# A change to a kernel

A Trainium2 kernel in Tile. Each change is traced through the code before it is run; then its result is given, and at the end why.

## The inputs

From the reference program:

~~~python
D_MODEL = 1024
BATCH = 1
SEQ = 512
DEPTH = 2
MLA_HEADS = 8
MLA_NOPE = 64
MLA_ROPE = 32
MLA_V = 64
MLA_Q_RANK = 256
MLA_KV_RANK = 128
ROPE_BASE = 10000.0
Q_BLOCK = 128
POS_MAX_OFFSET = 4096
MLSTM_HEADS = 4
MLSTM_DH = 64
MLSTM_CHUNK = 64
M_INIT = -1e30
SSD_HEADS = 4
SSD_HEADDIM = 64
SSD_GROUPS = 2
SSD_HPG = SSD_HEADS // SSD_GROUPS
SSD_STATE = 128
SSD_CONV = 5
SSD_CHUNK = 128
MLA_OUT = MLA_HEADS * MLA_V
MLSTM_W = MLSTM_HEADS * MLSTM_DH
SSD_INNER = SSD_HEADS * SSD_HEADDIM
MIX_WIDTH = MLA_OUT + MLSTM_W + SSD_INNER
SSD_CONV_DIM = SSD_INNER + 2 * SSD_GROUPS * SSD_STATE
IN_SIZES = (MLA_Q_RANK, MLA_KV_RANK, MLA_ROPE,
            MLSTM_W, MLSTM_W, MLSTM_W, MLSTM_W, 4 * MLSTM_HEADS,
            SSD_INNER, SSD_CONV_DIM, 2 * SSD_HEADS)
IN_WIDTH = sum(IN_SIZES)
N_GROUPS = 4
EXPERTS_PER_GROUP = 4
N_EXPERTS = N_GROUPS * EXPERTS_PER_GROUP
TOP_K = 2
D_EXPERT = 256
DEEPNORM_ALPHA = (2 * DEPTH) ** 0.25
DEEPNORM_BETA = (8 * DEPTH) ** -0.25
def setup_inputs(seed=0):
    out = dict(first_inputs(seed))
    for name, value in second_inputs(seed + 1).items():
        if name != "x":
            out[name + "_2"] = value
    return out
def setup_inputs(seed=0):
    import zlib
    import numpy as np
    out = dict(_drawn_inputs(seed))
    spreads = {}
    factors = {'mla_q_norm': 8.0,
     'mla_kv_norm': 8.0,
     'mlstm_norm': 6.533,
     'ssd_conv_b': 3.964,
     'ssd_d': 8.0,
     'ssd_norm': 4.462,
     'router_group_b': 5.733,
     'router_expert_b': 7.81}
    for name, (base, spread) in spreads.items():
        noise = np.random.default_rng([zlib.crc32(name.encode()), seed]).standard_normal(out[name].shape)
        drawn = base * np.exp(spread * noise) if base else spread * noise
        out[name] = __import__('jax').numpy.asarray(drawn.astype(out[name].dtype))
    for name, factor in factors.items():
        out[name] = (out[name] * factor).astype(out[name].dtype)
    return out
~~~

## The kernel

This version passes the check below. Parts that the changes do not touch are left out, as marked.

~~~python
import math
from contextlib import ExitStack
import numpy as np
import concourse.bass as bass
import concourse.tile as tile
from concourse import mybir
from concourse._compat import with_exitstack
from concourse.masks import make_identity
F32 = mybir.dt.float32
F16 = mybir.dt.float16
BF16 = mybir.dt.bfloat16
I32 = mybir.dt.int32
AF = mybir.ActivationFunctionType
ALU = mybir.AluOpType
AX = mybir.AxisListType
PSUM = bass.MemoryType.PSUM
DRAM = bass.MemoryType.DRAM
P = 128
T = 512
NT = 4
D = 1024
KD = 8
DEPTH = 2
AS = 16.0
NEG = -1.0e30
ALPHA = (2 * DEPTH) ** 0.25
NEXP = 16
CAP = 128
def pow2(fan_in):
    return float(2 ** round(math.log2(8.0 * math.sqrt(fan_in))))
WS_IN = pow2(1024)
WS_UQ = pow2(256)
WS_UKV = pow2(128)
# ... lines 34 to 39 stand in the diff
        self.tap = tap or (lambda *a: None)
        p = lambda name, bufs, **k: ctx.enter_context(self.pool(name, bufs, **k))
        self.cst = p("cst", 1)
        self.wst = p("wst", 2)
        self.wsp = p("wsp", 4)
        self.xtp = p("xtp", 1)
        self.sm = p("sm", 2)
        self.ps = p("ps", 1, space=PSUM)
        self.drg = p("drg", 1, space=DRAM)
        self.xT = self.xT_tiles(self.xtp, "xT")
        self.xn = "xn"
        self.consts()
    def pool(self, name, bufs=1, **k):
        return self.tc.tile_pool(name=name, bufs=bufs, reuse_waits="tile", **k)
    def acc(self, name="acc", tag=None):
        self.turn = not getattr(self, "turn", False)
        return self.ps.tile([P, 512], F32, tag=tag or ("acc" if self.turn else "acm"), name=name, bufs=2)
    def pss(self, name="pss"):
        return self.ps.tile([P, 512], F32, tag="s", name=name, bufs=2)
    def psx(self, name="psx"):
        return self.ps.tile([P, 512], F32, tag="acm", name=name, bufs=2)
    def pso(self, name="pso", dt=F32, n=512):
        return self.ps.tile([P, n], dt, tag="o", name=name, bufs=2)
    def consts(self):
# ... lines 64 to 71 left out
        nc.gpsimd.iota(rel, pattern=[[1, P]], base=0, channel_multiplier=-1,
# ... lines 73 to 81 left out
        sel = c.tile([8, 8], F16, name="sel0")
        nc.vector.tensor_scalar(sel, rel[:8, :8], 0.0, 256.0, op0=ALU.is_equal, op1=ALU.mult)
        self.sel = c.tile([8, 8, P], F16, name="sel")
        nc.vector.tensor_copy(self.sel, sel.unsqueeze(2).to_broadcast([8, 8, P]))
    def wstage(self, src, n, pool):
        st = pool.tile([P, 2048], F32, tag="wst", name="wst", bufs=2)
        self.nc.sync.dma_start(st[:, :n], src)
        return st
    def wsplit(self, st, n, scale, pool):
# ... lines 91 to 93 left out
        for a in range(0, n, 1024):
            b = min(n, a + 1024)
            nc.scalar.activation(wh[:, a:b], st[:, a:b], AF.Copy, scale=scale)
            nc.vector.scalar_tensor_tensor(wl[:, a:b], st[:, a:b], scale, wh[:, a:b],
                                           op0=ALU.mult, op1=ALU.subtract)
        return wh, wl
    def wload(self, src, n, scale):
        return self.wsplit(self.wstage(src, n, self.wst), n, scale, self.wsp)
    def split(self, hi, lo, src, scale=1.0):
        nc = self.nc
        self.last_act = nc.scalar.activation(hi, src, AF.Copy, scale=scale)
        nc.vector.scalar_tensor_tensor(lo, src, scale, hi, op0=ALU.mult, op1=ALU.subtract)
# ... lines 106 to 110 left out
    def rsqrt(self, name, a, n):
# ... lines 112 to 119 left out
        for _ in range(3):
# ... lines 121 to 127 left out
    def xT_tiles(self, pool, tag):
        return [pool.tile([P, KD, T], F16, tag=tag + i, name=tag + i) for i in "hl"]
    def xT_tile(self, src, t, dst, scale):
        nc = self.nc
        ts = slice(t * P, (t + 1) * P)
        for g in range(2):
            ps = self.pso("xT")
            for k in range(4):
                c = (4 * g + k) * P
                nc.tensor.transpose(ps[:, k * P:(k + 1) * P], src[:, c:c + P], self.idf)
            self.split(dst[0][:, 4 * g:4 * g + 4, ts], dst[1][:, 4 * g:4 * g + 4, ts],
                       ps.rearrange("p (k t) -> p k t", k=4), scale)
    def layernorm(self, x, src, u, g, b):
        nc = self.nc
        st = self.sm.tile([P, 2, 6], F32, name="ln_st")
        mv = self.sm.tile([P, 2], F32, name="ln_mv")
        for h in range(2):
            nc.vector.bn_stats(st[:, h, :], src[h])
        nc.vector.bn_aggr(mv, st.rearrange("p a b -> p (a b)"))
# ... lines 147 to 149 left out
        hs = [slice(h * 512, (h + 1) * 512) for h in range(2)]
        for h in range(2):
            nc.vector.scalar_tensor_tensor(x[:, hs[h]], src[h], mv[:, 0:1], g[:, hs[h]],
                                           op0=ALU.subtract, op1=ALU.mult)
        for h in range(2):
            nc.vector.scalar_tensor_tensor(x[:, hs[h]], x[:, hs[h]], rs, b[:, hs[h]], op0=ALU.mult, op1=ALU.add)
    def ln_rows(self, pool, ln, l, kind, u):
        g = self.load_row(pool, "lng", self.ap[ln + "_g"][l])
        b = self.load_row(pool, "lnb", self.ap[ln + "_b"][l])
        s = 1.0 if kind == "mix2" else AS
        if s * u != 1.0:
            self.nc.scalar.activation(g, g, AF.Copy, scale=s * u)
        if s != 1.0:
            self.nc.scalar.activation(b, b, AF.Copy, scale=s)
        return g, b
    def rms_x(self, pool, x, g):
        nc = self.nc
        xn = pool.tile([P, D], F32, tag=self.xn, name="xn", bufs=2)
        a = self.sm.tile([P, 1], F32, name="xn_a")
        nc.scalar.activation(xn, x, AF.Square, accum_out=a)
        nc.vector.tensor_scalar(a, a, 1.0 / D, 1e-6, op0=ALU.mult, op1=ALU.add)
# ... lines 171 to 173 left out
    def load_row(self, pool, name, ap, n=D):
        r = pool.tile([P, n], F32, tag=name, name=name)
        self.bcast_row(r, ap, n)
        return r
    def begin(self, kind, l):
        nx = {"kind": kind, "l": l}
        if kind != "out":
            nx["xT"] = self.xT
        if kind in ("moe", "mix2", "ffn2"):
# ... lines 183 to 188 stand in the diff
        if kind == "out":
            nc.sync.dma_start(self.out[0, t * P:(t + 1) * P, :], x)
            return
        if kind in ("mix2", "ffn2"):
            nc.scalar.dma_start(nx["res"][t * P:(t + 1) * P], x)
            self.xT_tile(self.rms_x(pool, x, g), t, nx["xT"], AS)
# ... lines 195 to 201 stand in the diff
                nc.scalar.activation(xa, x, AF.Copy, scale=ALPHA / AS)
            nc.gpsimd.tensor_tensor(xr[:, 1, :], x, xr[:, 0, :], op=ALU.subtract)
            nc.sync.dma_start(nx["rows"][t * P:(t + 1) * P, :], xr.rearrange("p a d -> p (a d)"))
            nc.sync.dma_start(nx["res"][t * P:(t + 1) * P], xa)
    def norm_gain(self, nx, pool):
        if nx["kind"] == "mix2":
            return self.load_row(pool, "ngain", self.ap["attn_g"][nx["l"]])
# ... lines 209 to 211 left out
    def mix_part(self, pool, k, src):
        ps = self.pso("mixT")
        for t in range(NT):
            self.nc.tensor.transpose(ps[:, t * P:(t + 1) * P], src[:, t, :], self.idf)
        self.split(self.mT[0][:, k, :], self.mT[1][:, k, :], ps, AS)
    def proj_out(self, l, key, cur, nx, ln=None):
        nc, tc = self.nc, self.tc
        with self.pool("po", 1) as po:
            m = self.mT
            g = self.norm_gain(nx, po)
            u = 1.0 / (AS * WS_IN)
            ws = WS_IN
            if ln is not None:
                u, ws = ALPHA * u, ws / ALPHA
                lg, lb = self.ln_rows(po, ln, l, nx["kind"], u)
            ch = [[self.wload(self.ap[key][l, h, k], 2048, ws) + (4,) for k in range(2)] for h in range(2)]
            for t in range(NT):
                x = po.tile([P, D], F32, tag="px", name="px", bufs=2)
                if ln is not None:
                    ps = [self.tm_gemm(m[0], m[1], ch[h], 512, t, "gO", res=(cur["xT"], h))
                          for h in range(2)]
                    self.layernorm(x, ps, u, lg, lb)
                else:
                    nc.scalar.dma_start(x, cur["res"][t * P:(t + 1) * P])
# ... lines 236 to 240 left out
    def bcast_row(self, dst, src_ap, n):
        self.nc.gpsimd.dma_start(dst, bass.AP(tensor=src_ap.tensor, offset=src_ap.offset,
                                              ap=[[0, dst.shape[0]], [1, n]]))
    def rope1_tables(self):
# ... lines 245 to 251 left out
        with self.pool("rp", 1) as rp:
            pi = rp.tile([P, T], I32, name="pi")
            pos = self.ap["positions"]
            nc.gpsimd.dma_start(pi, bass.AP(tensor=pos.tensor, offset=pos.offset, ap=[[0, P], [1, T]]))
# ... lines 256 to 275 left out
            ps = self.pso("tabk")
# ... lines 277 to 279 left out
    def params1(self, l):
        nc, c = self.nc, self.p1
        pr = {}
        for name, n in (("gq", 2), ("gkv", 1), ("cw", 6 * 6)):
# ... lines 284 to 289 left out
    def tm_gemm(self, xh, xl, chunks, n, t, name, tag=None, res=None):
        ps = self.acc(name, tag)
        parts = [(wh, wl, k) for wh, wl, ks in chunks for k in range(ks)]
        for i, (wh, wl, k) in enumerate(parts):
            self.mm3(ps[:, :n], xh[:, i, t * P:(t + 1) * P], xl[:, i, t * P:(t + 1) * P],
                     wh[:, k * n:(k + 1) * n], wl[:, k * n:(k + 1) * n], i == 0, i == len(parts) - 1)
            if i == 0 and res is not None:
                rows, h = res
                for j in range(4):
                    c = slice(j * P, (j + 1) * P)
# ... lines 300 to 303 left out
    def fm_gemm(self, xh, xl, chunks, n, c0, m, name, tag=None):
        ps = self.acc(name, tag)
        k0, last = 0, sum(c[2] for c in chunks) - 1
        for wh, wl, ks in chunks:
            for k in range(ks):
                kk = k0 + k
                self.mm3(ps[:m, :], wh[:, k * n + c0:k * n + c0 + m], wl[:, k * n + c0:k * n + c0 + m],
                         xh[:, kk, :], xl[:, kk, :], kk == 0, kk == last)
            k0 += ks
        return ps
    def block1(self, l, cur):
        with ExitStack() as es:
            with self.pool("p1") as self.p1:
# ... lines 317 to 322 stand in the diff
    def mixer1(self, l, cur):
        p1 = self.p1
        pr = self.params1(l)
        xh, xl = cur["xT"]
        self.mT = self.xT_tiles(p1, "mT")
        u = 1.0 / (AS * WS_IN)
        def load(key, i, n):
            return [self.wload(self.ap[key][l, i, h] if i is not None else self.ap[key][l, h],
                               4 * n, WS_IN) + (4,) for h in range(2)]
        r = lambda name: self.pool(name, side="right")
        cA = load("wA", None, 472)
        with self.pool("la") as la:
            with r("qa") as self.qa:
                with r("gp") as self.gp:
# ... lines 337 to 339 left out
                    for t in range(NT):
                        ps = self.tm_gemm(xh, xl, cA, 472, t, "gA", "acc")
                        self.nc.scalar.activation(pa[:, t, :], ps[:, :472], AF.Copy, scale=u)
# ... lines 343 to 350 left out
            with r("qm") as qm, r("m1") as m1:
                with r("s1") as self.q1, r("s2") as s2:
                    sd = self.ssd_tiles()
                    for b in (2, 4, 0, 3, 5, 1):
                        self.ssd_conv(b, pr, xh, xl, cC, cD, sd, u)
                    self.ssd_gate(xh, xl, cC, sd, u)
# ... lines 357 to 361 left out
                ml = self.mlstm_proj(qm, pr, xh, xl, cE, cB, u)
# ... lines 363 to 373 left out
    def gates1(self, l, pr, pa):
# ... lines 375 to 384 left out
        nc.scalar.activation(e, e, AF.Exp, scale=-1.0)
# ... lines 386 to 414 left out
        for nm, src in (("rowL", mt), ("rowI", mi)):
            ps = self.pso(nm)
            for t in range(NT):
                nc.tensor.transpose(ps[:, t * P:(t + 1) * P], src[:, t, :], self.idf)
            r = self.gp.tile([P, T], F32, tag="g3" if nm == "rowL" else "g4", name=nm)
            nc.scalar.activation(r, ps, AF.Copy)
            rows.append(r)
        L, I = rows
# ... lines 423 to 432 left out
        nc.vector.tensor_tensor(ub, I, cs_, op=ALU.subtract)
# ... lines 434 to 442 left out
        fr, br = slice(0, 32), slice(64, 96)
# ... lines 444 to 484 left out
        ps = self.pso("decb")
# ... lines 486 to 492 left out
        for i, src in enumerate((ub, we, mm_)):
# ... lines 494 to 502 left out
    def mla_latents(self, la, pr, pa, ss):
# ... lines 504 to 525 left out
        for j in range(4):
            ps = self.psx("cT")
            for t in range(NT):
                src = kr[:, t, :] if j == 3 else pa[:, t, j * P:(j + 1) * P]
# ... lines 530 to 537 left out
    def mla(self, p1, l, lat):
# ... lines 539 to 548 left out
        scale = 96.0 ** -0.5
        HG = 2
# ... lines 551 to 555 left out
        def project(g):
            mx = p2.tile([P, NT, HG], F32, name="mx")
# ... lines 558 to 595 left out
        ps = self.pso("mxT")
# ... lines 597 to 638 left out
    def pv(self, out, terms):
        mm = self.nc.tensor.matmul
        for i, (p, b, v) in enumerate(terms):
            bs, first, last = slice(b * P, (b + 1) * P), i == 0, i == len(terms) - 1
# ... lines 643 to 659 left out
    def ssd_conv(self, b, pr, xh, xl, cC, cD, sd, u):
        nc, p1, p2 = self.nc, self.q1, self.p2
        cw = pr["cw"].rearrange("p (b k) -> p b k", b=6)
# ... lines 663 to 676 left out
        nc.scalar.activation(th, y, AF.Tanh, scale=0.5)
# ... lines 678 to 712 left out
        ps = self.pss("diag")
# ... lines 714 to 719 left out
    def ssd_core(self, s2, m1, g, pr, sd, u):
# ... lines 721 to 724 left out
        xg = xs[:, :, gc].rearrange("p t (e d) -> p t e d", e=2)
# ... lines 726 to 744 left out
        st = s2.tile([P, NT, 2, P], F32, tag="sst", name="sst", bufs=2)
# ... lines 746 to 757 left out
        ps = self.blocks(B, C)
# ... lines 759 to 782 left out
        for half in range(2):
            ps, c = self.psx("ssI"), 0
            for t in (2 * half, 2 * half + 1):
                a, b = self.DST[t]
                n = (b - a) * P
                nc.tensor.matmul(ps[:, c:c + n], C[:, t * P:(t + 1) * P],
                                 st[:, t, a:b].rearrange("p d n -> p (d n)"), start=True, stop=True)
# ... lines 790 to 808 left out
    def mlstm_proj(self, p1, pr, xh, xl, cE, cB, u):
# ... lines 810 to 812 left out
        for i in range(4):
            ps = self.fm_gemm(xh, xl, cE, 512, i * P, P, "gE", "acc")
            x = p1.tile([P, T], F32, name="ml%d" % i)
            nc.scalar.activation(x, ps, AF.Copy, scale=u if i < 2 else u / 8.0)
            (q if i < 2 else k).append(x)
            if i >= 2:
                pt = self.psx("mkT")
                for t in range(NT):
                    nc.tensor.transpose(pt[:, t * P:(t + 1) * P], x[:, t * P:(t + 1) * P], self.idf)
                nc.scalar.activation(kt[:, i - 2], pt.rearrange("p (t f) -> p t f", t=NT), AF.Copy)
# ... lines 823 to 827 left out
        for t in range(NT):
            ps = self.tm_gemm(xh, xl, cB, 512, t, "gvo", "acc")
            nc.scalar.activation(v[:, t, :, 0:64], ps[:, 0:256].rearrange("p (h d) -> p h d", h=4), AF.Copy, scale=u)
# ... lines 831 to 833 left out
    def mlstm_head(self, p1, h, mo, q, k, kt, v, og):
        nc, p2 = self.nc, self.p2
        i, r = h // 2, slice(64 * (h % 2), 64 * (h % 2) + 64)
        if h % 2 == 0:
# ... lines 838 to 841 left out
            for d_ in range(2):
                ts = slice(P * (1 - d_), P * (4 - d_))
# ... lines 844 to 846 left out
        for d_ in range(2):
            t3 = slice(d_, d_ + 3)
            nc.vector.tensor_tensor(vw[:, t3, d_], v[:, t3, h],
                                    self.wec[:, t3, 2 * d_, h:h + 1].to_broadcast([P, 3, 66]), op=ALU.mult)
        ps, c, U = self.psx("mlU"), 0, {}
# ... lines 852 to 859 left out
        for d_ in range(2):
            ts = (1, 2, 3) if d_ == 0 else (2, 1, 0)
            step = 1 if d_ == 0 else -1
            nc.scalar.activation(self.mst[r, ts[0], d_], U[ts[0] - step, d_], AF.Copy)
# ... lines 864 to 868 left out
        ps = self.blocks(k[i][r], q[i][r])
        for d_ in range(2):
            e = dk[:, d_].rearrange("p c i -> p (c i)")
            nc.vector.tensor_tensor(e, ps, e, op=ALU.mult)
            o = self.pso("lo")
            for t in range(NT):
                inter = self.DST[t][0] <= d_ < self.DST[t][1]
                c = slice(t * 66, t * 66 + 65)
# ... lines 877 to 886 left out
            if d_ == 0:
                hs = mo[:, :, 64 * (h % 2):64 * (h % 2) + 64]
                nc.vector.tensor_tensor(hs, o3[:, :, :64], den.to_broadcast([P, NT, 64]), op=ALU.mult)
            else:
                tmp = p2.tile([P, NT, 64], F32, tag="ltmp", name="ltmp", bufs=1)
                nc.vector.tensor_tensor(tmp, o3[:, :, :64], den.to_broadcast([P, NT, 64]), op=ALU.mult)
                nc.vector.tensor_tensor(hs, hs, tmp, op=ALU.add)
    def mlstm_norm(self, i, mo, og):
# ... lines 895 to 898 left out
        nc.vector.tensor_reduce(mu, m4, axis=AX.X, op=ALU.add)
# ... lines 900 to 907 left out
        rs = self.rsqrt("ml_rs", va, 2 * NT).rearrange("p (t e) -> p t e", t=NT)
        nc.vector.tensor_tensor(m4, m4, rs.unsqueeze(3).to_broadcast([P, NT, 2, 64]), op=ALU.mult)
        nc.vector.tensor_tensor(mo, mo, og[:, :, P * i:P * i + P], op=ALU.mult)
    def moe_consts(self):
        nc, c = self.nc, self.c1
        self.tri = c.tile([P, P], F16, name="tri")
# ... lines 914 to 921 stand in the diff
                       allow_small_or_imprecise_dtypes=True)
        self.rev4 = c.tile([P, 4], F32, name="rev4")
        nc.gpsimd.iota(self.rev4, pattern=[[-1, 4]], base=4, channel_multiplier=0,
                       allow_small_or_imprecise_dtypes=True)
    def first_max(self, mp, v, name):
        nc = self.nc
        n = v.shape[2]
        m = mp.tile([P, NT, n, 1], F32, name=name + "m")
        oh = mp.tile([P, NT, n, 4], F32, name=name + "o")
        k = mp.tile([P, NT, n, 1], F32, name=name + "k")
        fl = lambda x: x.rearrange("p t n e -> p (t n) e")
        rev = self.rev4.unsqueeze(1).to_broadcast([P, NT * n, 4])
        nc.vector.tensor_reduce(m, v, axis=AX.X, op=ALU.max)
        nc.vector.tensor_tensor(oh, v, m.to_broadcast([P, NT, n, 4]), op=ALU.is_equal)
        nc.vector.tensor_tensor(fl(oh), fl(oh), rev, op=ALU.mult)
        nc.vector.tensor_reduce(k, oh, axis=AX.X, op=ALU.max)
        nc.vector.tensor_tensor(fl(oh), fl(oh), fl(k).to_broadcast([P, NT * n, 4]), op=ALU.is_equal)
        return oh, m
    def moe(self, l, cur):
        nc, tc = self.nc, self.tc
        with ExitStack() as es:
            mp = es.enter_context(self.pool("mp", 1))
            m2 = es.enter_context(self.pool("m2", 2))
            xh, xl = cur["xT"]
            xr_d = cur["rows"]
            wr = mp.tile([P, KD, 20], F32, name="wr")
            nc.gpsimd.dma_start(wr, self.ap["w_r"][l])
            wrh = mp.tile([P, KD, 20], F16, name="wrh")
            wrl = mp.tile([P, KD, 20], F16, name="wrl")
            self.split(wrh, wrl, wr, WS_IN)
            rb = mp.tile([P, 20], F32, name="rb")
            self.bcast_row(rb, self.ap["r_b"][l], 20)
            ps = self.pss("rlog")
            for t in range(NT):
                for k in range(KD):
                    self.mm3(ps[:, 20 * t:20 * t + 20], xh[:, k, t * P:(t + 1) * P], xl[:, k, t * P:(t + 1) * P],
                             wrh[:, k], wrl[:, k], k == 0, k == KD - 1)
            lg = mp.tile([P, NT, 20], F32, name="lg")
            nc.vector.scalar_tensor_tensor(lg, ps[:, :80].rearrange("p (t e) -> p t e", t=NT),
                                           1.0 / (AS * WS_IN), rb.unsqueeze(1).to_broadcast([P, NT, 20]),
                                           op0=ALU.mult, op1=ALU.add)
            lg5 = lg.rearrange("p t (g e) -> p t g e", g=5)
            oh5, m5 = self.first_max(mp, lg5, "r1")
            oh, gm = oh5[:, :, 0], m5[:, :, 0]
            s2 = mp.tile([P, NT, 4, 4], F32, name="s2")
# ... lines 967 to 969 left out
            o2, m2_ = self.first_max(mp, s2, "r2")
            msk = mp.tile([P, NT, NEXP], F32, name="msk")
            cmb = mp.tile([P, NT, NEXP], F32, name="cmb")
            mskh = mp.tile([P, NT, NEXP], F16, name="mskh")
# ... lines 974 to 978 left out
            ge = mp.tile([P, NT, 4], F32, name="gexp")
            nc.vector.tensor_tensor(ge, lg[:, :, 0:4], gm.to_broadcast([P, NT, 4]), op=ALU.subtract)
            nc.scalar.activation(ge, ge, AF.Exp)
            gp = mp.tile([P, NT, 1], F32, name="gp")
            nc.vector.tensor_reduce(gp, ge, axis=AX.X, op=ALU.add)
            nc.vector.reciprocal(gp, gp)
            w2 = mp.tile([P, NT, 4, 1], F32, name="w2")
            w1 = mp.tile([P, NT, 4, 1], F32, name="w1")
# ... lines 987 to 996 left out
            ps = self.pso("pos")
            for t in range(NT):
                for t2 in range(t + 1):
                    nc.tensor.matmul(ps[:, NEXP * t:NEXP * (t + 1)], self.tri if t2 == t else self.ones_h,
                                     mskh[:, t2], start=t2 == 0, stop=t2 == t)
            pos = mp.tile([P, NT, NEXP], F32, name="pos")
            nc.vector.tensor_copy(pos, ps[:, :NT * NEXP].rearrange("p (t e) -> p t e", t=NT))
            inb = mp.tile([P, NT, NEXP], F32, name="inb")
            nc.vector.scalar_tensor_tensor(inb, pos, float(CAP), msk, op0=ALU.is_lt, op1=ALU.mult)
            ovf = mp.tile([P, NT, NEXP], F32, name="ovf")
            nc.vector.tensor_tensor(ovf, msk, inb, op=ALU.subtract)
# ... lines 1008 to 1013 stand in the diff
            cr = mp.tile([P, NT, NEXP], F32, name="cr")
            nc.vector.tensor_scalar(cr, cmb, 4096.0, None, op0=ALU.mult)
            for i in range(1, 4):
                nc.vector.tensor_copy(V[:, :, :, i], cr)
                if i < 3:
                    nc.vector.tensor_tensor(cr, cr, V[:, :, :, i], op=ALU.subtract)
            us = 1.0 / (AS * WS_IN)
            oc = mp.tile([P, 1], F32, name="oc")
            nc.vector.tensor_reduce(oc, ovf, axis=AX.XY, op=ALU.add)
            och = mp.tile([P, 1], F16, name="och")
            nc.vector.tensor_copy(och, oc)
            ps = self.pso("ovc")
            nc.tensor.matmul(ps[:1, :1], och, self.ones_h[:, :1], start=True, stop=True)
            oi = mp.tile([1, 1], I32, name="oi")
            nc.vector.tensor_copy(oi, ps[:1, :1])
            cov = mp.tile([P, NEXP, NT], F32, name="cov")
# ... lines 1030 to 1032 left out
            st, ws = [], []
            def keep(c):
                if c % 10 >= 2 * self.EW and c < 40:
                    return self.wsp
                return self.ew[c % 10 // self.EW % 2]
            def stage(n):
                while len(st) < min(n, 3 * NEXP):
# ... lines 1040 to 1077 stand in the diff
                for i in range(2):
                    pt = self.pso("xgT", F16, 1024)
                    for k in range(KD):
                        nc.tensor.transpose(pt[:, k * P:(k + 1) * P], xg[:, i * D + k * P:i * D + (k + 1) * P],
                                            self.idh)
                    s = m2.tile([P, KD, P], F16, tag="xgt%d" % i, name="xgt%d" % i)
# ... lines 1084 to 1107 stand in the diff
                nps = front(e + 1, xt[e + 1]) if e + 1 < NEXP else None
# ... lines 1109 to 1122 stand in the diff
            return nx
    def expert_in(self, gu, xk):
        ps = self.acc("gu", "acc")
        for k in range(KD):
            hi, lo = xk(k)
            if k % 4 == 0:
                wh, wl = gu(k // 4)
            s = slice((k % 4) * 512, (k % 4 + 1) * 512)
            self.mm3(ps, hi, lo, wh[:, s], wl[:, s], k == 0, k == KD - 1)
        return ps
    def expert_out(self, m2, ps, dn, c, put):
        nc = self.nc
        us = 1.0 / (AS * WS_IN)
        th = m2.tile([P, 256], F32, tag="eth", name="eth")
        nc.scalar.activation(th, ps[:, :256], AF.Tanh, scale=0.5 * us)
        nc.vector.scalar_tensor_tensor(th, th, 1.0, ps[:, :256], op0=ALU.add, op1=ALU.mult)
        nc.vector.scalar_tensor_tensor(th, th, c, ps[:, 256:], op0=ALU.mult, op1=ALU.mult)
        pt = self.pss("hT")
        for k in range(2):
            nc.tensor.transpose(pt[:, k * P:(k + 1) * P], th[:, k * P:(k + 1) * P], self.idf)
        hh = m2.tile([P, 2, P], F16, tag="ehh", name="ehh")
        hl = m2.tile([P, 2, P], F16, tag="ehl", name="ehl")
        self.split(hh, hl, pt[:, :256].rearrange("p (k t) -> p k t", k=2), AS)
        dn = dn()
        for n in range(2):
            py = self.acc("ey", "acm")
            for k in range(2):
                s = slice(k * 1024 + n * 512, k * 1024 + (n + 1) * 512)
                self.mm3(py, hh[:, k], hl[:, k], dn[0][:, s], dn[1][:, s], k == 0, k == 1)
            put(n, py)
    def overflow(self, l, mp, m2, oi, cov, xh, xl, cur):
        nc, tc = self.nc, self.tc
        n = nc.values_load(oi[:1, :1], min_val=0, max_val=2 * T)
# ... lines 1156 to 1162 stand in the diff
                        self.split(w[0][:, h], w[1][:, h], st, scale)
                    return w
                for t in range(NT):
                    c = m2.tile([P, 1], F32, tag="ovc", name="ovc")
                    nc.vector.tensor_copy(c, cov[:, bass.ds(e, 1), t])
                    x = m2.tile([P, D], F32, tag="mx", name="mx")
                    nc.scalar.dma_start(x, cur["res"][t * P:(t + 1) * P])
                    def put(h, ps):
                        xs = x[:, h * 512:(h + 1) * 512]
                        nc.vector.scalar_tensor_tensor(xs, ps, 1.0 / (AS * WS_DN), xs, op0=ALU.mult, op1=ALU.add)
                    ps = self.expert_in(lambda i: load(self.ap["w_gu"][l, e, i], WS_IN),
                                        lambda k: (xh[:, k, t * P:(t + 1) * P], xl[:, k, t * P:(t + 1) * P]))
                    self.expert_out(m2, ps, lambda: load(self.ap["w_dn"][l, e], WS_DN), c, put)
                    nc.scalar.dma_start(cur["res"][t * P:(t + 1) * P], x)
    def rope2_tables(self):
        c = self.cst
        self.cs2 = c.tile([P, NT, 2, 32], F32, name="cs2")
        self.nc.sync.dma_start(self.cs2, self.ap["c_rope2"])
    def mixer2(self, l, cur):
        nc, tc = self.nc, self.tc
        with ExitStack() as es:
            b0 = es.enter_context(self.pool("b0", 1))
            self.mT = self.xT_tiles(b0, "mT")
            with self.pool("p2", 2) as self.p2, self.pool("b1", 1) as self.b1:
                self.ptp, self.npt = self.p2, (9, 2)
                self.mix2(l, cur)
            nx = self.begin("ffn2", l)
            self.proj_out(l, "w_out_2", cur, nx)
            return nx
    def mix2(self, l, cur):
        nc, b1 = self.nc, self.b1
        xh, xl = cur["xT"]
        u = 1.0 / (AS * WS_IN)
# ... lines 1196 to 1218 left out
        def values(ch, nh, tag, h0):
            v = self.values(b1, tag, nh, 512 // nh, h0, nh)
            for t in range(NT):
                self.put_values(v, t, self.tm_gemm(xh, xl, ch, 512, t, "gV2", "acc"), u)
            return v
        ti = table(3)
        iq = self.qk_heads(xh, xl, load(0), ti, False, True, u)
        wi = [self.wload(self.ap["w2i"][l], KD * 72, WS_IN) + (8,)]
        iw = b1.tile([P, NT, 8], F32, name="iw")
        ik = self.idx_key(xh, xl, wi, ti, u, iw)
        sc = self.idx_scores(iq, ik, iw)
        v = values(load(3), 8, "vv", 4)
        qk_m = self.qk_heads(xh, xl, load(2), table(0), True, False, u)
        td = table(1)
        qk_0 = self.qk_heads(xh, xl, load(4), td, True, False, u)
# ... lines 1234 to 1237 left out
        def dput(h, ot):
            i, m = divmod(h, 2)
            for half, o in enumerate(ot):
# ... lines 1241 to 1267 left out
        qk_1 = self.qk_heads(xh, xl, load(5), td, True, False, u)
        diff(0, qk_0)
        qk_s = self.qk_heads(xh, xl, load(1), table(2), True, False, u)
# ... lines 1271 to 1280 left out
    def diff_lambda(self, l):
# ... lines 1282 to 1290 left out
        nc.vector.tensor_reduce(s, pr, axis=AX.X, op=ALU.add)
# ... lines 1292 to 1318 left out
    def qk_heads(self, xh, xl, ch, tab, norm, all_q, u):
        nc, p2 = self.nc, self.p2
        ra = p2.tile([P, 2, NT, 4, 64], F32, tag="ra", name="ra", bufs=2)
        st = p2.tile([P, 2, NT, 4, 128], F16, tag="qst", name="qst", bufs=1)
        ss = self.sm.tile([P, 2, NT, 4], F32, tag="qkss", name="qkss")
        for t in range(NT):
            ps = self.tm_gemm(xh, xl, ch, 512, t, "gqk", "acc")
            self.rope(ra[:, :, t], ps, tab, t, 2, 4)
            if norm:
                sq = p2.tile([P, 512], F32, tag="rsq", name="rsq")
                nc.scalar.activation(sq, ps, AF.Square, scale=u)
                nc.vector.tensor_reduce(ss[:, :, t], sq.rearrange("p (a h d) -> p a h d", a=2, h=4),
                                        axis=AX.X, op=ALU.add)
# ... lines 1332 to 1337 left out
        for a in range(2):
# ... lines 1339 to 1353 left out
            else:
                sl = p2.tile([P, NT, 4, 64], F16, tag="lst", name="lst", bufs=1)
# ... lines 1356 to 1366 left out
    def idx_key(self, xh, xl, ch, tab, u, iw):
        nc, p2 = self.nc, self.p2
        st = p2.tile([P, NT, 2, 128], F16, tag="lst", name="ist", bufs=1)
# ... lines 1370 to 1417 left out
    def attend(self, qk, nh, v, vs, mask, put):
        nc, p2 = self.nc, self.p2
        q, kd, kl = qk
        scale = 64 ** -0.5
        mx = p2.tile([P, NT, nh], F32, tag="mx2", name="mx2")
# ... lines 1423 to 1458 left out
    def ffn2(self, l, cur):
        nc, tc = self.nc, self.tc
        with ExitStack() as es:
# ... lines 1462 to 1465 left out
            xh, xl = cur["xT"]
# ... lines 1467 to 1490 left out
            for n in range(2):
# ... lines 1492 to 1498 left out
                ws = [load(c) for c in range(3, 6)]
                for t in range(NT):
                    for c in range(3, 6):
                        mm(ps[t], ws[c - 3], 4 * c, 4 if c < 5 else 2, t)
                    xt = xs[t][:, n * 512:(n + 1) * 512]
# ... lines 1504 to 1532 left out
def prepare(inp):
# ... lines 1534 to 1559 left out
    cw=[]
# ... lines 1561 to 1568 left out
    def wo(w): return np.stack([np.stack([kmaj(w[l][:,h*512:(h+1)*512],8) for h in range(2)]) for l in range(DEPTH)])
# ... lines 1570 to 1574 left out
    gu=np.concatenate([i["expert_w_gate"],i["expert_w_up"]],3)
# ... lines 1576 to 1610 left out
~~~

## The check

Each version is built for the chip and then run in the instruction-level simulator with its race detector on. The run must end, and the outputs must be finite and agree with the reference within bounds. A version can fail by a data race, a semaphore race, a deadlock, NaN or inf, wrong values, a read of memory that it has not written, or a refusal by the build. The simulator fills memory that was never written with NaN and refuses most reads of bytes that still belong to an earlier tile. Tile gives a tile its slot at its first write; tiles of one tag take their slots in the order in which the code first writes them, while other ready work may be reordered; a deadlock over slots is found when the kernel is built. The race detector takes semaphore waits and drains, with what follows from them, as order. Queue order serves between TensorE's matmuls and transposes, except in the row-tile case below; on another engine it does not order a compute instruction's write after an earlier compute instruction's read, whatever the distance. It also counts as data races, when nothing orders them, two engines on one PSUM bank and 32-partition quadrant, reads included; two matmuls from different row tiles of one tiling mode into one bank and quadrant; and two Pool instructions in which different Q7 cores both read or both write the same 16 partitions, the cores being counted from each operand's start partition. A wait on an engine's compute instruction covers its earlier compute instructions. Most reads of SBUF or PSUM bytes last written under another tensor's name are refused, padding included.

## Change 1, to the kernel above

~~~diff
--- before.py
+++ after.py
@@ -34,6 +34,7 @@
 WS_DN = pow2(256)
 WS_FD = pow2(2816)
 class Kern:
+    NL = 2
     EW = 3
     def __init__(self, ctx, tc, ap, out, tap=None):
         self.ctx, self.tc, self.nc, self.ap, self.out = ctx, tc, tc.nc, ap, out
@@ -183,6 +184,7 @@
             nx["res"] = self.drg.tile([T, D], F32, name="res", bufs=2)
         if kind == "moe":
             nx["rows"] = self.drg.tile([T, 2 * D], F16, name="rows", bufs=2)
+            nx["xrow"] = []
         return nx
     def finish(self, nx, pool, t, x, g=None, scale=1.0):
         nc, kind = self.nc, nx["kind"]
@@ -195,7 +197,8 @@
             return
         self.xT_tile(x, t, nx["xT"], scale)
         if kind == "moe":
-            xr = pool.tile([P, 2, D], F16, tag="xrow", name="xrow", bufs=2)
+            xr = self.xg.tile([P, 2, D], F16, tag="xg", name="xrow")
+            nx["xrow"].append(xr)
             xa = pool.tile([P, D], F32, tag="xa", name="xa", bufs=2)
             with self.tc.issue_after(self.last_act.ins):
                 nc.scalar.activation(xr[:, 0, :], x, AF.Copy)
@@ -317,6 +320,7 @@
                 with self.pool("p2", 2) as self.p2, self.pool("dr", 1, space=DRAM) as self.dr:
                     self.mixer1(l, cur)
                 self.ew = [es.enter_context(self.pool("ew%d" % i, self.EW, side="right")) for i in range(2)]
+                self.xg = es.enter_context(self.pool("xg", 4, side="right"))
                 nx = self.begin("moe", l)
                 self.proj_out(l, "w_out", cur, nx, "ln1")
             return self.moe(l, nx)
@@ -914,8 +918,8 @@
         nc.vector.tensor_scalar(self.tri, self.m_gt, 0.0, None, op0=ALU.is_lt)
         self.ones_h = c.tile([P, P], F16, name="ones_h")
         nc.vector.memset(self.ones_h, 1.0)
-        self.iota_h = c.tile([P, P], F16, name="iota_h")
-        nc.gpsimd.iota(self.iota_h, pattern=[[1, P]], base=0, channel_multiplier=0,
+        self.iota_h = c.tile([P, T], F16, name="iota_h")
+        nc.gpsimd.iota(self.iota_h, pattern=[[1, T]], base=0, channel_multiplier=0,
                        allow_small_or_imprecise_dtypes=True)
         self.tok = c.tile([P, NT], F32, name="tok")
         nc.gpsimd.iota(self.tok, pattern=[[P, NT]], base=0, channel_multiplier=1,
@@ -1008,6 +1012,28 @@
             posm = mp.tile([P, NT, NEXP], F32, name="posm")
             nc.vector.scalar_tensor_tensor(posm, pos, 1.0, inb, op0=ALU.add, op1=ALU.mult)
             nc.vector.tensor_scalar(posm, posm, -1.0, None, op0=ALU.add)
+            def onehots(e0):
+                ohs = m2.tile([P, NT, 2, P], F16, tag="ohs", name="ohs")
+                for e in range(2):
+                    for t in range(NT):
+                        nc.vector.tensor_scalar(ohs[:, t, e], self.iota_h[:, :P], posm[:, t, e0 + e:e0 + e + 1], None,
+                                                op0=ALU.is_equal)
+                return ohs
+            def select(ohs, e):
+                xt = [m2.tile([P, KD, P], F16, tag="xgt%d" % i, name="xgt%d" % i) for i in range(2)]
+                for h in range(2):
+                    for i in range(2):
+                        ps = (self.pso, self.psx)[i]("sel")
+                        for k in range(4):
+                            c = (4 * h + k) * P
+                            for t in range(NT):
+                                nc.tensor.matmul(ps[:, k * P:(k + 1) * P], cur["xrow"][t][:, i, c:c + P], ohs[:, t, e],
+                                                 start=t == 0, stop=t == NT - 1)
+                        (nc.scalar.copy, nc.vector.tensor_copy)[i](xt[i][:, 4 * h:4 * h + 4],
+                                                                   ps.rearrange("p (k t) -> p k t", k=4))
+                return xt
+            ohs = onehots(0)
+            xt = [select(ohs, 0)]
             V = mp.tile([P, NT, NEXP, 5], F16, name="V")
             nc.gpsimd.memset(V[:, :, :, 4], 1.0)
             nc.vector.tensor_copy(V[:, :, :, 0], self.tok.unsqueeze(2).to_broadcast([P, NT, NEXP]))
@@ -1040,38 +1066,48 @@
                     c = len(st)
                     e, i = divmod(c, 3)
                     src = self.ap["w_gu"][l, e, i] if i < 2 else self.ap["w_dn"][l, e]
-                    st.append(self.wstage(src, 2048, self.wst if c in (6, 7) or c >= 10 and c % 2 else self.ew[0]))
+                    i = c - 10
+                    if i >= 0 and i % 6 < 2:
+                        s = self.xtp.tile([P, 2048], F32, tag=("xTh", "xTl")[i % 6], name="wst")
+                        nc.sync.dma_start(s, src)
+                        st.append(s)
+                    else:
+                        st.append(self.wstage(src, 2048, self.wst if c in (6, 7) or i % 6 in (2, 3) else self.ew[0]))
             def fetch(n):
                 while len(ws) < min(n, 3 * NEXP):
                     c = len(ws)
                     stage(c + 1)
                     ws.append(self.wsplit(st[c], 2048, WS_IN if c % 3 < 2 else WS_DN, keep(c)))
+            def front(e, xt):
+                fetch(3 * e + 3)
+                return self.expert_in(lambda i: ws[3 * e + i], lambda k: (xt[0][:, k], xt[1][:, k]))
             fetch(2 * self.EW)
             stage(10)
+            ps = front(0, xt[0])
+            xt.append(select(ohs, 1))
             self.overflow(l, mp, m2, oi, cov, xh, xl, cur)
+            stage(12)
             sidx = mp.tile([P, 2, NEXP], I32, name="sidx")
             cw = mp.tile([P, NEXP], F32, name="cwt")
-            def slots(e0, g):
-                eg = slice(e0, e0 + g)
+            row = mp.tile([P, NEXP], F32, name="row")
+            def slots(e0, ohs):
+                eg = slice(e0, e0 + 2)
                 ps = self.pss("slots")
-                ohs = m2.tile([P, NT, g, P], F16, tag="ohs", name="ohs")
-                for e in range(g):
-                    for t in range(NT):
-                        nc.vector.tensor_scalar(ohs[:, t, e], self.iota_h, posm[:, t, e0 + e:e0 + e + 1], None,
-                                                op0=ALU.is_equal)
+                for e in range(2):
                     for t in range(NT):
                         nc.tensor.matmul(ps[:, 5 * e:5 * e + 5], ohs[:, t, e], V[:, t, e0 + e],
                                          start=t == 0, stop=t == 3)
                 sl = m2.tile([P, 2, 5], F32, tag="sl", name="sl")
-                nc.vector.tensor_copy(sl[:, :g], ps[:, :5 * g].rearrange("p (e c) -> p e c", e=g))
-                nc.vector.tensor_copy(sidx[:, 0, eg], sl[:, :g, 0])
-                nc.vector.tensor_scalar(sl[:, :g, 4], sl[:, :g, 4], -1024.0, 1024.0, op0=ALU.mult, op1=ALU.add)
-                nc.vector.tensor_tensor(sidx[:, 1, eg], sl[:, :g, 4], sl[:, :g, 0], op=ALU.add)
-                nc.vector.tensor_tensor(cw[:, eg], sl[:, :g, 3], sl[:, :g, 2], op=ALU.add)
-                nc.vector.tensor_tensor(cw[:, eg], cw[:, eg], sl[:, :g, 1], op=ALU.add)
+                nc.vector.tensor_copy(sl, ps[:, :10].rearrange("p (e c) -> p e c", e=2))
+                nc.vector.tensor_copy(sidx[:, 0, eg], sl[:, :, 0])
+                nc.vector.tensor_scalar(sl[:, :, 4], sl[:, :, 4], -1024.0, 1024.0, op0=ALU.mult, op1=ALU.add)
+                nc.vector.tensor_tensor(row[:, eg], sl[:, :, 4], sl[:, :, 0], op=ALU.add)
+                nc.vector.tensor_copy(sidx[:, 1, eg], row[:, eg])
+                nc.vector.tensor_tensor(cw[:, eg], sl[:, :, 3], sl[:, :, 2], op=ALU.add)
+                nc.vector.tensor_tensor(cw[:, eg], cw[:, eg], sl[:, :, 1], op=ALU.add)
                 return nc.vector.tensor_scalar(cw[:, eg], cw[:, eg], 0.5 * us * us / 4096.0, None, op0=ALU.mult)
             def tokens(e):
-                xg = m2.tile([P, 2 * D], F16, tag="xg", name="xg", bufs=3)
+                xg = self.xg.tile([P, 2 * D], F16, tag="xg", name="xg")
                 nc.gpsimd.indirect_dma_start(out=xg, out_offset=None, in_=xr_d,
                                              in_offset=bass.IndirectOffsetOnAxis(ap=sidx[:, 0, e:e + 1], axis=0))
                 xt = []
@@ -1084,24 +1120,29 @@
                     nc.scalar.copy(s, pt.rearrange("p (k t) -> p k t", k=KD))
                     xt.append(s)
                 return xt
-            def front(e, xt):
-                fetch(3 * e + 3)
-                return self.expert_in(lambda i: ws[3 * e + i], lambda k: (xt[0][:, k], xt[1][:, k]))
             def back(e, ps):
-                yt = m2.tile([P, D], F32, tag="yt", name="yt")
+                if e < NEXP - self.NL:
+                    yt = m2.tile([P, D], F32, tag="yt", name="yt")
+                    def put(n, py):
+                        nc.scalar.activation(yt[:, n * 512:(n + 1) * 512], py, AF.Copy, scale=1.0 / (AS * WS_DN))
+                    self.expert_out(m2, ps, lambda: ws[3 * e + 2], cw[:, e:e + 1], put)
+                    nc.gpsimd.indirect_dma_start(out=cur["res"], in_=yt, in_offset=None,
+                                                 out_offset=bass.IndirectOffsetOnAxis(ap=sidx[:, 1, e:e + 1], axis=0),
+                                                 bounds_check=T - 1, oob_is_err=False, compute_op=ALU.add)
+                    return
+                y = m2.tile([P, 2, D], F16, tag="yt", name="y")
+                oht = m2.tile([P, 2 * T], F16, tag="ohs", name="oht")[:, :T]
+                nc.vector.tensor_scalar(oht, self.iota_h, row[:, e:e + 1], None, op0=ALU.is_equal)
                 def put(n, py):
-                    nc.scalar.activation(yt[:, n * 512:(n + 1) * 512], py, AF.Copy, scale=1.0 / (AS * WS_DN))
+                    s = slice(n * 512, (n + 1) * 512)
+                    self.split(y[:, 0, s], y[:, 1, s], py, 1.0 / WS_DN)
                 self.expert_out(m2, ps, lambda: ws[3 * e + 2], cw[:, e:e + 1], put)
-                nc.gpsimd.indirect_dma_start(out=cur["res"], in_=yt, in_offset=None,
-                                             out_offset=bass.IndirectOffsetOnAxis(ap=sidx[:, 1, e:e + 1], axis=0),
-                                             bounds_check=T - 1, oob_is_err=False, compute_op=ALU.add)
-            slots(0, 1)
-            last = slots(1, 1)
-            xt = [tokens(0), tokens(1)]
+                ys.append((oht, y))
+            last = slots(0, ohs)
             with tc.issue_after(last.ins):
                 fetch(10)
-            ps = front(0, xt[0])
-            slots(2, 2)
+            slots(2, onehots(2))
+            ys, mx = [], []
             for e in range(NEXP):
                 if e + 2 < NEXP:
                     xt.append(tokens(e + 2))
@@ -1109,14 +1150,26 @@
                 back(e, ps)
                 ps = nps
                 if e % 2 == 0 and e + 4 < NEXP:
-                    slots(e + 4, 2)
+                    slots(e + 4, onehots(e + 4))
+                if e == NEXP - self.NL - 1:
+                    for t in range(NT):
+                        x = self.xg.tile([P, D], F32, tag="xg", name="mx")
+                        nc.sync.dma_start(x, cur["res"][t * P:(t + 1) * P])
+                        mx.append(x)
+            self.xT = self.xT_tiles(self.xtp, "xT")
             nx = self.begin("mix1", l + 1) if l + 1 < DEPTH else self.begin("mix2", 0)
             gain = self.norm_gain(nx, mp)
             self.xn = "yt"
             g, b = self.ln_rows(mp, "ln2", l, nx["kind"], 1.0)
-            for t in range(NT):
-                x = m2.tile([P, D], F32, tag="mx", name="mx")
-                nc.scalar.dma_start(x, cur["res"][t * P:(t + 1) * P])
+            for t, x in enumerate(mx):
+                for h in range(2):
+                    hs = slice(h * 512, (h + 1) * 512)
+                    ps = self.acc("ysum")
+                    for i, (oht, y) in enumerate(ys):
+                        for j in range(2):
+                            nc.tensor.matmul(ps, oht[:, t * P:(t + 1) * P], y[:, j, hs],
+                                             start=i + j == 0, stop=i == self.NL - 1 and j == 1)
+                    nc.vector.scalar_tensor_tensor(x[:, hs], ps, 1.0 / AS, x[:, hs], op0=ALU.mult, op1=ALU.add)
                 self.layernorm(x, [x[:, :512], x[:, 512:]], 1.0, g, b)
                 self.finish(nx, m2, t, x, gain)
             self.xn = "xn"
@@ -1156,7 +1209,7 @@
         with tc.If(n > 0):
             with tc.For_i(0, NEXP, 1) as e:
                 def load(src, scale):
-                    w = [m2.tile([P, 2048], F16, tag="xg", name="wo", bufs=3) for _ in range(2)]
+                    w = [self.xg.tile([P, 2048], F16, tag="xg", name="wo") for _ in range(2)]
                     for h in (slice(0, D), slice(D, 2 * D)):
                         st = m2.tile([P, D], F32, tag="yt", name="wos")
                         nc.sync.dma_start(st, src[:, h])
~~~

### Trace

1. Hunks in order.
- `NL = 2` is added.
- `begin`: `nx["xrow"] = []`.
- `finish`: `xr` moves from `pool` (2 bufs) to `self.xg`, tag `xg`, and is kept in a list.
- `block1`: new right-side pool `xg`, 4 bufs.
- `moe_consts`: `iota_h` grows from 128 to 512 columns.
- `moe`: new `onehots` (tag `ohs`) and `select` (PSUM tags `o` and `acm`, SBUF tags `xgt0/1`).
- `stage`: some weights now land under `xTh`/`xTl` in `xtp`.
- `front(0)` and both selects precede `overflow`; `slots` gains `row`.
- `back`: the last two experts keep `y` (tag `yt`) and `oht` (tag `ohs`).
- `mx` loads come from `xg` after expert 13, `self.xT` is reallocated, and `ysum` matmuls run per t.
- `overflow`: `wo` comes from `self.xg`.

2. Tag `xg`. One slot is 4 KiB: `[P,2,D]` F16, `[P,2*D]` F16, `[P,D]` F32 and `[P,2048]` F16 are all 4096 bytes. The `xrow` tiles for t=0..3 fill the four slots. Their readers are the subtract in `finish`, the DMA to `rows` and the selects for experts 0 and 1, and `xt.append(select(ohs, 1))` stands before `overflow`. So all four can be released before `wo` is first written. Later come `tokens(2)`..`tokens(15)`, each read only by its own transposes. At e=13 `tokens(15)` precedes the four `mx` tiles, and for e=14, 15 the condition `e + 2 < NEXP` is false. Four live `mx` tiles in four slots, with no later request: closed.

3. Does `select` compute what the gather did? The stationary operand is `xrow[t][:, i, c:c+P]` (tokens × features) and the moving one is `ohs[:, t, e]` (tokens × slots), so the output is features × slots. That matches `xgt` as `[P, KD, P]`. Each slot has at most one nonzero term, so the F16 values come back exactly. An empty slot gives zeros instead of row 0, and its weight `cw` is 0. `posm` is -1 for a token not taken, which matches no iota value.
PSUM: groups k=0..3 share a bank. Each finishes its four t before the next `start=True`, which clears bits and not data, as the Trainium skill's PSUM page states. Closed.

4. PSUM slots. The `ps` of `front(0)` holds one `acc` bank across `overflow`. There `expert_in` asks for `acc` per t and releases it in `expert_out`, so the second bank serves. `select` uses `o` and `acm`, `hT` uses `s` and `ey` uses `acm`. No holder waits on a tile behind itself. The name `ps` is not overwritten outside: `select`, `slots` and `overflow` have their own locals, and `ps = self.pso("ovc")` is earlier. Closed.

5. Staging. For c<10, `i = c - 10` is negative. c=0 gives -10%6=2 and c=1 gives 3, both in `self.wst`; c=2..5 give 4, 5, 0, 1 and go to `ew[0]`, c=4, 5 because of `i >= 0`. c=6, 7 go to `wst` and 8, 9 to `ew[0]`. `fetch(6)` consumes 0..5 one by one, so `stage(10)` finds two free slots in each pool. c=10, 11 go to `xTh`, `xTl`; 12, 13 to `wst`; 14, 15 to `ew[0]`; 16, 17 to `xTh`, `xTl`; the last pair there is 46, 47. Sizes: `[P,8,512]` F16 and `[P,2048]` F32 are both 8192 bytes.
Does c=10 destroy `xh` while it is needed? Its readers are the router and `overflow`; `stage(12)` stands after `overflow`, and the two `tag="xTh"` tiles share one slot with waits. At the end c=46 and 47 are split by `front(15)`, and then `self.xT = self.xT_tiles(...)` gives fresh tiles before `begin` takes them. `xT_tile` writes them over all four t before the next block reads them whole. Closed.

6. Converted weights. `keep(c)` is unchanged: c=0..2 `ew[0]`, 3..5 `ew[1]`, 6..9 `wsp`. `front(0)` now runs before `fetch(10)` and needs only 0..2. c=12 needs the slot of c=2, released by `back(0)`, while `fetch(12)` comes in `front(3)` at e=2. `fetch(10)` sits behind `last`, which depends on `V` and `ohs` and not on weights 6..9. No cycle.

7. Tag `xgt0/1`, 2 bufs. `xt[0]` and `xt[1]` come from the selects. `tokens(2)` at e=0 takes the slot of `xt[0]`, read by `front(0)` already. `tokens(3)` at e=1 takes that of `xt[1]`, read by `front(1)` at e=0. Closed.

8. Tag `ohs`, 2 bufs. `ohs(0)` is read by both selects and `slots(0)`; `onehots(14)` comes at e=10. `oht` for 14 and 15 takes both slots after `slots(12)` and `slots(14)`. Only `[:, :T]` is written and only that part is read. Closed.

9. Tag `yt`, 2 bufs. `y(14)` and `y(15)` occupy both slots until the `ysum` of t=3. `self.xn = "yt"` makes `rms_x` ask for the same tag when `nx["kind"]` is `mix2` (l=1): at t=0 in the code, before the `ysum` of t=1..3. Is this a deadlock? `xn(0)` waits for all eight `ysum` groups. Those need `oht`, `y` and `acc`/`acm` banks. A bank is released by the `scalar_tensor_tensor` into its own `mx` tile, which depends on no `xn` or `layernorm`. `finish` asks only for `o` in PSUM, so no `acc`/`acm` request stands behind `xn(0)` in tag order. Even if `rsqrt` shares hidden tags between `layernorm` and `rms_x`, the `ysum` chain uses none of them. The matmuls of t=1..3 are ready work and may go ahead of `xn(0)`; the graph has no cycle. Time is lost, not progress. For l=0 the kind is `mix1` and no `xn` is made.

10. Values of the last two. `py` carries AS·WS_DN; `self.split(..., py, 1.0 / WS_DN)` leaves AS, and `1.0 / AS` removes it. `row` is token + 1024·(1 − occupied), F32 and exact; iota up to 511 is exact in F16, and an empty slot at 1024 matches nothing. `oht[:, t]` is slots × tokens and `y` is slots × features, so the result is tokens × features. `start=i + j == 0` is true once and `stop` only at i=1, j=1. A token in both experts is summed. Closed.

11. DRAM. `mx` reads `cur["res"]` after `back(13)` in the code, and experts 14 and 15 no longer write it. The read must wait for the accumulating DMAs' completion; `res` is a pool tile, so the wait is generated. The move to the sync queue changes no dependency.

12. Space. During `proj_out`, xg adds 16 KiB and the old `xrow` removes 8. During `moe`, 16 replaces 12, plus 0.75 KiB for `iota_h` and 64 bytes for `row`. Printed pools in `moe`: wst 16, wsp 32, xtp 16, ew 64, xg 16, m2 about 32, mp about 18, in all about 194 KiB against about 208. Constants and `sm` are partly left out, so the total cannot be closed, but the printed ones are small. Right-side pools close after `moe`, in stack order from `es`.

13. Operands: `select` reads PSUM by ScalarE and VectorE into SBUF F16, which is legal. Pool touches no PSUM.

14. No fault follows from the steps. The riskiest new access is `xn` in tag `yt` behind `y(14)` and `y(15)`, closed by `ps = self.acc("ysum")`, whose banks depend on nothing behind `xn`. Hidden SBUF totals are the remaining doubt. The forecast is a pass.

Verdict before the run: it passes the check (chance of passing: 77 in 100).

### Result

The version deadlocked.

~~~text
DeadlockException: Deadlock detected!
Tile wst_4268 (needed by I-4269, InstDMACopy from kernel.py::1072) is waiting for a slot of tag 'xTh' of pool 'xtp' (bufs=1); all of that tag's slots are held by xTh_75.
Tile wst_4270 (needed by I-4271, InstDMACopy from kernel.py::1072) is waiting for a slot of tag 'xTl' of pool 'xtp' (bufs=1); all of that tag's slots are held by xTl_76.
Tile wst_4682 (needed by I-4683, InstDMACopy from kernel.py::89) is waiting for a slot of tag 'wst' (without tag= or offset=, a tile's tag is its name) of pool 'wst' (bufs=2); all of that tag's slots are held by wst_3786, wst_3788.
Tile wst_4698 (needed by I-4699, InstDMACopy from kernel.py::89) is waiting for a slot of tag 'wst' (without tag= or offset=, a tile's tag is its name) of pool 'ew0' (bufs=2); all of that tag's slots are held by wst_3790, wst_3792.
Tile ohs_4426 (needed by I-4427, InstTensorScalarPtr from kernel.py::1019) is waiting for a slot of tag 'ohs' (without tag= or offset=, a tile's tag is its name) of pool 'm2' (bufs=2); all of that tag's slots are held by ohs_3634, ohs_4317.
Tile gu_3924 (needed by I-3907, BassTileConditionalBlock from kernel.py::1209) is waiting for a slot of tag 'acc' of pool 'ps' (bufs=2); only 1 of that tag's slots is held (by gu_3794), but this control-flow block can't start until as many are free as its body uses.
If the tiles on a line above must be live at the same time, raise bufs= for their tag or give some of them another tag.
  line 1660, in kernel: with tile.TileContext(nc) as tc:
~~~

## Trying a fix

The last line names the root: the block at 1209 (`tc.If` in `overflow`) needs as many free `acc` slots as its body uses. Only `gu_3794` is held, yet of `bufs=2` one free slot does not suffice: the body makes a `gu` per t and takes both. `gu_3794` comes from the added `ps = front(0, xt[0])` before `overflow`; `back(0)`, its reader, needs `cw` from `slots(0, ohs)` and stands behind the block. Step 4 let the second bank serve. The `xTh`, `xTl`, `wst` and `ohs` waits follow, their holders' readers lying in or after the block. A repair must keep `acc` empty across it. Tag `o` is unused in `expert_in`, `expert_out` and `overflow`, so expert 0 can stay early there; moving `front(0)` would undo that.

~~~diff
--- before.py
+++ after.py
@@ -1081,5 +1081,6 @@
             def front(e, xt):
                 fetch(3 * e + 3)
-                return self.expert_in(lambda i: ws[3 * e + i], lambda k: (xt[0][:, k], xt[1][:, k]))
+                return self.expert_in(lambda i: ws[3 * e + i], lambda k: (xt[0][:, k], xt[1][:, k]),
+                                      "acc" if e else "o")
             fetch(2 * self.EW)
             stage(10)
@@ -1175,6 +1176,6 @@
             self.xn = "xn"
             return nx
-    def expert_in(self, gu, xk):
-        ps = self.acc("gu", "acc")
+    def expert_in(self, gu, xk, tag="acc"):
+        ps = self.acc("gu", tag)
         for k in range(KD):
             hi, lo = xk(k)
~~~

The block finds both `acc` banks free, and its body asks for no `o`. Expert 0 holds one `o` bank until `back(0)`; `select(ohs, 1)` and `tokens(2)` take the other one tile at a time, and neither waits for `back(0)`. Both shapes fill one 2 KiB bank, so PSUM does not grow. What remains is a fault hidden behind the block, such as the `yt` order at the end or the values of the last two experts. Chance of passing: 80 in 100.

The patched version passed the check.

The build now orders everything, and the check passes; the patched version was not run on a chip. The patch cures the fault for the check and keeps expert 0 ahead of the block. It gives up one `o` bank until `back(0)`. "A repair must keep `acc` empty across it" is too strong: by the code, `expert_in` could instead take `acm` when called from `overflow`.

## Why change 1 failed

Tile schedules all that stands under `tc.If` as one discrete unit, and the message adds that such a unit starts only when its slots are free together. One `acc` slot was held and the block still waited, so it needs both.

What keeps `back(0)` behind the block is tag order, not its place in the code alone. Its `eth` and `hT` tiles share tags with tiles first written inside the block, and the `slots` tile, from which `cw` comes, shares tag `s` with `hT`. Tiles of one tag are first written in code order. The block therefore waits for `back(0)`, and `back(0)` for the block.

Before the change `front(0)` came after `overflow`, so no `gu` tile was live across the block.

On a chip. The build stops while the instructions are being ordered, so no program exists and nothing reaches a chip.

The trace in hindsight. Step 4 went wrong. It saw that the `ps` of `front(0)` "holds one `acc` bank across `overflow`" and concluded that "the second bank serves". That treats the body as instructions that take one slot at a time. Counting the body's `acc` tiles (four, over two slots) against the one held would have raised the deadlock. "No holder waits on a tile behind itself" was also untrue of expert 0's `gu`.

Step 5 called the `xTh` reuse closed because `stage(12)` follows `overflow`; that holds only if the block can start. Step 6 misplaced a fetch: `front(3)` calls `fetch(12)`, which stops at c=11, so c=12 is converted in `front(4)`; this changes no verdict. Step 9 holds: the patched version keeps `y` in tag `yt` and passed.

To carry over. When work is moved ahead of a `tc.If` block and its tile stays live across it, count the slots of that tag that the whole body uses against those still free. Then check whether the holder's release has to come after the block, through data that the block writes or through tags that it uses first.
